# A change to a kernel

A Trainium2 kernel in Tile. Each change is traced through the code before it is run; then its result is given, and at the end why.

## The inputs

From the reference program:

~~~python
D_MODEL = 1024
BATCH = 1
SEQ = 256
DEPTH = 1
RWKV_HEAD_DIM = 64
RWKV_DIM = D_MODEL // 2
RWKV_HEADS = RWKV_DIM // RWKV_HEAD_DIM
DECAY_RANK = 64
ICLR_RANK = 64
GATE_RANK = 128
GN_EPS = 64e-5
ATTN_HEAD_DIM = 64
ATTN_DIM = D_MODEL // 2
ATTN_HEADS = ATTN_DIM // ATTN_HEAD_DIM
MOBA_BLOCK = 256
MOBA_TOPK = 3
Q_BLOCK = 128
ROPE_THETA = 500000.0
ROPE_DIM = ATTN_HEAD_DIM // 4
NEG_INF = -1e30
N_BRANCHES = 2
N_EXPERTS = 32
TOP_K = 4
D_EXPERT = D_MODEL
SWIGLU_LIMIT = 7.0
SWIGLU_ALPHA = 1.702
EXPERT_ROW_BLOCK = 128
DEEPNORM_ALPHA = (2.0 * DEPTH) ** 0.25
DEEPNORM_BETA = (8.0 * DEPTH) ** -0.25
LN_EPS = 1e-5
RWKV_COLS = 3 * RWKV_DIM + DECAY_RANK + ICLR_RANK + GATE_RANK
ATTN_COLS = 3 * ATTN_DIM
GATE_COLS = N_BRANCHES * D_MODEL
IN_COLS = RWKV_COLS + ATTN_COLS + GATE_COLS
RWKV_SPLITS = (RWKV_DIM, 2 * RWKV_DIM, 3 * RWKV_DIM, 3 * RWKV_DIM + DECAY_RANK, 3 * RWKV_DIM + DECAY_RANK + ICLR_RANK)
kernel_name = 'rwkv7_moba_gated_hybrid_moe_block'
~~~

The reference program's inputs, by name, type and shape:

~~~text
x: float32 [1, 256, 1024]
ln1_g: float32 [1, 1024]
ln1_b: float32 [1, 1024]
ln2_g: float32 [1, 1024]
ln2_b: float32 [1, 1024]
w_in: float32 [1, 1024, 5376]
shift_mix: float32 [1, 1792]
decay_w0: float32 [1, 512]
decay_up: float32 [1, 64, 512]
iclr_a0: float32 [1, 512]
iclr_up: float32 [1, 64, 512]
gate_up: float32 [1, 128, 512]
k_k: float32 [1, 512]
k_a: float32 [1, 512]
r_k: float32 [1, 8, 64]
gn_g: float32 [1, 512]
gn_b: float32 [1, 512]
w_branch_rwkv: float32 [1, 512, 1024]
w_branch_attn: float32 [1, 512, 1024]
w_out: float32 [1, 1024, 1024]
router_w: float32 [1, 1024, 32]
router_b: float32 [1, 32]
expert_w_in: float32 [1, 32, 1024, 2048]
expert_b_in: float32 [1, 32, 2048]
expert_w_out: float32 [1, 32, 1024, 1024]
expert_b_out: float32 [1, 32, 1024]
~~~

## The kernel

This version passes the check below. Parts that the changes do not touch are left out, as marked.

~~~python
from contextlib import ExitStack
import numpy as np
import concourse.bass as bass
import concourse.tile as tile
from concourse import mybir
from concourse._compat import with_exitstack
F32 = mybir.dt.float32
F32R = mybir.dt.float32r
BF16 = mybir.dt.bfloat16
I32 = mybir.dt.int32
U8 = mybir.dt.uint8
AF = mybir.ActivationFunctionType
ALU = mybir.AluOpType
PSUM = bass.MemoryType.PSUM
P = 128
T = 256
NB = T // P
D = 1024
KD = D // P
HD = 64
RW = 512
E = 32
F = 1024
CAP = 64
TOPK = 4
ALPHA = 2.0 ** 0.25
LN_EPS = 1e-5
GN_EPS = 64e-5
DECAY_C = float(np.exp(np.float64(-0.5)))
SENT = 3.0e38
SUB = 16
LEVELS = (16, 32, 64)
RW_COLS = 1792
ATT0 = RW_COLS
GATE0 = RW_COLS + 1536
RING_A = 3
RING_B = 5
RING_C = 7
RING_D = 4
C_ID, C_ONE, C_CEN, C_PERM, C_COS, C_SIN, C_CAUS, C_EYE, C_MQ, C_LEV, C_END = 0, 128, 256, 384, 512, 768, 1024, 1280, 1536, 1540, 1796
M_SC, M_LEV, M_END = 0, 256, 256 + 256 * len(LEVELS)
# ... lines 42 to 45 left out
    same = (p[:, None] // HD) == (p[None, :] // HD)
# ... lines 47 to 71 left out
def hybrid_block_kernel(ctx: ExitStack, tc: tile.TileContext, A, out, dbg=None):
    nc = tc.nc
    dbg = dbg or {}
    def L(name):
        return A[name][0]
    const = ctx.enter_context(tc.tile_pool(name="const", bufs=1))
    ring_a = ctx.enter_context(tc.tile_pool(name="ring_a", bufs=RING_A))
    ident = const.tile([P, P], F32, name="ident")
    one_row = const.tile([1, P], F32, name="one_row")
    nc.gpsimd.memset(one_row, 1.0)
    iota = const.tile([P, CAP], F32, name="iota")
    nc.gpsimd.iota(iota, pattern=[[1, CAP]], base=1, channel_multiplier=0, allow_small_or_imprecise_dtypes=True)
    mx = ExitStack()
    mixp = mx.enter_context(tc.tile_pool(name="mixp", bufs=1))
    cf = mixp.tile([P, C_LEV], F32, name="cf")
    cm = mixp.tile([P, M_END], U8, name="cm")
# ... lines 88 to 90 left out
    wsp = mx.enter_context(tc.tile_pool(name="wsp", bufs=2))
    px_ctx = ExitStack()
    pg = px_ctx.enter_context(tc.tile_pool(name="pg", bufs=2, space=PSUM))
    pw = px_ctx.enter_context(tc.tile_pool(name="pw", bufs=4, space=PSUM))
    pa = px_ctx.enter_context(tc.tile_pool(name="pa", bufs=2, space=PSUM))
    tmp_ctx = ExitStack()
    tp = tmp_ctx.enter_context(tc.tile_pool(name="tp", bufs=1, side="right"))
    tp2 = tmp_ctx.enter_context(tc.tile_pool(name="tp2", bufs=2, side="right"))
    def work():
        return pw.tile([P, 512], F32, name="w")
    def awork():
        return pa.tile([P, 512], F32, name="a")
    nc.scalar.dma_start(out=ident, in_=A["cf"][:, 0:P])
    x_sb = ring_a.tile([P, 2048], F32, name="ring").rearrange("p (b d) -> p b d", b=NB)
# ... lines 105 to 109 left out
    def halves(t, k):
        return t[0].rearrange("p (k c) -> p k c", k=k), t[1].rearrange("p (k c) -> p k c", k=k)
    def split(raw, n=2, pool=True):
        hi = wsp.tile([P, 2048], F32R, name="wh")
        lo = wsp.tile([P, 2048], F32R, name="wl")
        s = 2048 // n
        for i in range(n):
            sl = slice(i * s, (i + 1) * s)
            nc.scalar.copy(out=hi[:, sl], in_=raw[:, sl])
            eng = nc.gpsimd if pool and i % 2 else nc.vector
            eng.tensor_tensor(out=lo[:, sl], in0=raw[:, sl], in1=hi[:, sl].bitcast(F32), op=ALU.subtract)
        return hi, lo
    def load(view, k):
        raw = ring_a.tile([P, 2048], F32, name="ring")
        nc.sync.dma_start(out=raw.rearrange("p (k c) -> p k c", k=k), in_=view)
        return raw
    def chunk(view, k):
        return halves(split(load(view, k)), k)
    def col_chunk(col):
        return chunk(w_in[:, :, col:col + 256], KD)
# ... lines 130 to 132 left out
    rows = mixp.tile([nvec, P], F32, name="rows")
# ... lines 134 to 136 left out
        src = L(n)
# ... lines 138 to 144 left out
    ups = tp.tile([P, RW], F32, name="ups")
    nc.sync.dma_start(out=ups[0:64, :], in_=L("decay_up"))
    nc.sync.dma_start(out=ups[64:128, :], in_=L("iclr_up"))
    gup = tp.tile([P, RW], F32, name="gup")
    nc.sync.dma_start(out=gup, in_=L("gate_up"))
    nc.sync.dma_start(out=cf[:, P:C_LEV], in_=A["cf"][:, P:C_LEV])
    lev_t = tp.tile([P, 2 * P], F32, name="rope_s")
# ... lines 152 to 157 left out
    eps_g = const.tile([P, 1], F32, name="eps_g")
    nc.gpsimd.memset(eps_g, GN_EPS)
    eps_l = const.tile([P, 1], F32, name="eps_l")
    nc.gpsimd.memset(eps_l, LN_EPS)
    reset = tp.tile([P, 4, 129], F32, name="reset")
    nc.gpsimd.memset(reset, 1.0)
    nc.gpsimd.memset(reset[:, :, 0:1], 0.0)
    sc_t = tp.tile([P, 8, 512], F32, name="sc_t")
    nc.vector.memset(sc_t, 0.0)
    blk = tp.tile([P, SUB, 32], F32, name="blk")
    nc.vector.memset(blk, 0.0)
    sigw = tp.tile([P, 4, 129], F32, name="sigw")
    nc.gpsimd.memset(sigw[:, :, 0:1], 0.0)
    xh = mixp.tile([P, KD, T], F32R, name="xh")
    xl = mixp.tile([P, KD, T], F32R, name="xl")
    for k2 in range(KD // 2):
        ps = work()
# ... lines 175 to 178 left out
        sl = slice(2 * k2, 2 * k2 + 2)
        psv = ps.rearrange("p (k t) -> p k t", k=2)
        nc.scalar.copy(out=xh[:, sl, :], in_=psv)
        nc.vector.tensor_tensor(out=xl[:, sl, :], in0=psv, in1=xh[:, sl, :].bitcast(F32), op=ALU.subtract)
    vec = mixp.tile([P, nvec], F32, name="vec")
    ps = work()
    nc.tensor.transpose(out=ps[:, 0:nvec], in_=rows, identity=ident[0:nvec, 0:nvec])
    nc.vector.tensor_copy(out=vec, in_=ps[:, 0:nvec])
    omm = mixp.tile([P, 14], F32, name="omm")
    nc.vector.tensor_scalar(out=omm, in0=vec[:, 0:14], scalar1=-1.0, scalar2=1.0, op0=ALU.mult, op1=ALU.add)
    omka = mixp.tile([P, 4], F32, name="omka")
    nc.vector.tensor_scalar(out=omka, in0=vec[:, V_KA:V_KA + 4], scalar1=-1.0, scalar2=1.0, op0=ALU.mult, op1=ALU.add)
    def vc(base, i):
        return vec[:, base + i:base + i + 1]
    def three(ps, a, b, first, last, same_first=True):
        nc.tensor.matmul(ps, lhsT=a[0], rhs=b[0], start=first, stop=False)
        nc.tensor.matmul(ps, lhsT=a[0], rhs=b[1], start=False, stop=False)
        nc.tensor.matmul(ps, lhsT=a[1], rhs=b[0], start=False, stop=last)
    def gemm_cm(w):
        ps = pg.tile([P, 512], F32, name="g")
        for c in range(2):
            for k in range(KD):
                cs = slice(c * P, (c + 1) * P)
                three(ps[:, c * T:(c + 1) * T], (w[0][:, k, cs], w[1][:, k, cs]), (xh[:, k, :], xl[:, k, :]), k == 0, k == KD - 1)
        return ps
    def gemm_tm(w):
        ps = pg.tile([P, 512], F32, name="g")
        for b in range(NB):
            for k in range(KD):
                bs = slice(b * P, (b + 1) * P)
                three(ps[:, b * 256:(b + 1) * 256], (xh[:, k, bs], xl[:, k, bs]), (w[0][:, k, :], w[1][:, k, :]), k == 0, k == KD - 1)
        return ps
    def shifted(ps, col, dst):
        for c in range(2):
            ct = col // P + c
            pc = ps[:, c * T:(c + 1) * T]
            nc.scalar.activation(out=dst[:, c, :], in_=pc, func=AF.Copy, scale=omm[:, ct:ct + 1])
            nc.vector.scalar_tensor_tensor(out=dst[:, c, 1:T], in0=pc[:, 0:T - 1], scalar=vec[:, ct:ct + 1], in1=dst[:, c, 1:T], op0=ALU.mult, op1=ALU.add)
    ps = gemm_cm(halves(split(lora, 4, False), KD))
    lo_t = tp.tile([P, 2, T], F32, name="lo_t")
# ... lines 219 to 221 left out
    yr = [mixp.tile([P, 4, T], F32R, name=n) for n in ("yrh", "yrl")]
    ya = [mixp.tile([P, 4, T], F32R, name=n) for n in ("yah", "yal")]
    def rwkv_half(hf):
        def t4(name, pool=tp):
            return pool.tile([P, 512], F32, name=name)
        def v3(t):
            return t.rearrange("p (c t) -> p c t", c=2)
        def v4(t):
            return t.rearrange("p (c t) -> p c t", c=4)
# ... lines 231 to 243 left out
        nc.scalar.copy(out=g_t, in_=psgt)
# ... lines 245 to 249 left out
        cum = tp.tile([P, 4, 129], F32, name="cum")
        nc.vector.tensor_tensor_scan(out=cum.rearrange("p b t -> p (b t)"), data0=reset.rearrange("p b t -> p (b t)"), data1=sigw.rearrange("p b t -> p (b t)"), initial=0.0, op0=ALU.mult, op1=ALU.add)
        rel = tp.tile([P, 4, 129], F32, name="rel")
        nc.vector.tensor_tensor(out=rel, in0=cum, in1=cum[:, :, 64:65].to_broadcast([P, 4, 129]), op=ALU.subtract)
        fs = tp.tile([P, 2], F32, name="fs")
# ... lines 255 to 265 left out
        ps = work()
        nc.tensor.matmul(ps, lhsT=bones, rhs=sq, start=True, stop=True)
# ... lines 268 to 277 left out
        ar = tp.tile([P, 4, 2, P], F32, name="ar")
# ... lines 279 to 288 left out
        ps = work()
        nc.tensor.matmul(ps, lhsT=bones, rhs=prod, start=True, stop=True)
        nc.vector.tensor_tensor(out=bon, in0=ps, in1=v_t, op=ALU.mult)
        vt = tp.tile([P, 4, P], F32, name="er")
        ps = work()
        for i in range(4):
            nc.tensor.transpose(out=ps[:, i * P:(i + 1) * P], in_=v4(v_t)[:, i, :], identity=ident)
        nc.scalar.copy(out=vt, in_=v4(ps))
        bkt = tp.tile([P, 2, 2, P], F32, name="ek")
        ps = work()
        for q, src in enumerate((bt, kt)):
# ... lines 300 to 302 left out
        nc.scalar.copy(out=bkt.rearrange("p q c n -> p (q c n)"), in_=ps)
        y_t = t4("ea")
        def lev(i, tr):
            o = M_LEV + i * 256 + (P if tr else 0)
            return cm[:, None, o:o + P].to_broadcast([P, 4, P])
# ... lines 308 to 318 left out
        xt = tp.tile([P, 8, P], F32, name="xt")
        xm = tp.tile([P, 8, P], F32, name="xm")
# ... lines 321 to 327 left out
        rows_t = tp.tile([P, SUB, 2, SUB], F32, name="ea")
        nc.vector.transpose(out=rows_t.rearrange("p t q s -> p (t q s)"), in_=blk.rearrange("p t c -> p (t c)"))
        pair = tp.tile([P, 2, SUB, SUB], F32, name="rel")
        nn, pr = pair[:, 0], pair[:, 1]
        nc.vector.tensor_tensor(out=nn, in0=rows_t[:, :, 0, :], in1=rows_t[:, :, 1, :], op=ALU.add)
        xb = tp.tile([P, SUB, SUB], F32, name="xb")
# ... lines 334 to 339 left out
        back = tp.tile([P, SUB, 32], F32, name="cum")
        nc.vector.transpose(out=back.rearrange("p t c -> p (t c)"), in_=rows_t.rearrange("p t q s -> p (t q s)"))
        for i in range(4):
            rs = slice(32 * i, 32 * i + 32)
            nc.scalar.copy(out=xt[rs, :, rs].rearrange("p u (q t) -> p u q t", q=2), in_=back[rs, :, 0:16].rearrange("p t (u q) -> p u q t", q=2))
        for c in range(2):
            ps = work()
            for u in range(4):
                nc.tensor.transpose(out=ps[:, u * P:(u + 1) * P], in_=xt[:, 4 * c + u, :], identity=ident)
            nc.scalar.copy(out=xm[:, 4 * c:4 * c + 4, :], in_=v4(ps))
        for li in range(len(LEVELS)):
            zts = []
            for c in range(2):
                zt = tp2.tile([P, 4, P], F32, name="zt")
                pz = work()
                for u in range(4):
                    nc.tensor.matmul(pz[:, u * P:(u + 1) * P], lhsT=sc_t[:, 4 * c + u, 0:P], rhs=xm[:, 4 * c + u, :], start=True, stop=True)
                nc.scalar.copy(out=zt, in_=v4(pz))
                zts.append(zt)
            for c in range(2):
                zt = zts[c]
                us = slice(4 * c, 4 * c + 4)
                pxt = work()
                for u in range(4):
                    nc.tensor.matmul(pxt[:, u * P:(u + 1) * P], lhsT=zt[:, u, :], rhs=xt[:, 4 * c + u, :], start=True, stop=True)
                if li < len(LEVELS) - 1:
                    px = work()
                    for u in range(4):
                        nc.tensor.matmul(px[:, u * P:(u + 1) * P], lhsT=xt[:, 4 * c + u, :], rhs=zt[:, u, :], start=True, stop=True)
                    nc.vector.copy_predicated(out=xm[:, us, :], mask=lev(li, False), data=v4(px))
                nc.vector.copy_predicated(out=xt[:, us, :], mask=lev(li, True), data=v4(pxt))
        s0s = [None, None]
        for b in range(NB):
            wss = []
            for c in range(2):
                i = 2 * c + b
                sc, s0 = sc_t[:, 4 * c:4 * c + 4, :], s0s[c]
                w_s = tp2.tile([P, P], F32, name="w_s")
                ps0 = work()
                pws = (ps0, work() if b else ps0)
                for h in range(2):
                    u = b * 2 + h
                    hs = slice(h * HD, (h + 1) * HD)
                    if b:
                        nc.tensor.matmul(pws[h][:, hs], lhsT=ar[hs, i, 0, :], rhs=s0[hs, :], start=True, stop=False)
                    nc.tensor.matmul(pws[h][:, hs], lhsT=sc[:, u, 256:384], rhs=vt[:, i, hs], start=not b, stop=True)
                    if b:
                        nc.scalar.copy(out=w_s[:, hs], in_=pws[h][:, hs])
                if not b:
                    nc.scalar.copy(out=w_s, in_=ps0[:, 0:P])
                wss.append(w_s)
            uss = []
            for c in range(2):
                u_s = tp2.tile([P, P], F32, name="u_s")
                ps = work()
                for h in range(2):
                    u = b * 2 + h
                    hs = slice(h * HD, (h + 1) * HD)
                    nc.tensor.matmul(ps[:, hs], lhsT=xt[:, 4 * c + u, :], rhs=wss[c][:, hs], start=True, stop=True)
                nc.scalar.copy(out=u_s, in_=ps[:, 0:P])
                uss.append(u_s)
            for c in range(2):
                i = 2 * c + b
                sc, u_s = sc_t[:, 4 * c:4 * c + 4, :], uss[c]
                if b == 0:
                    s0 = tp2.tile([P, HD], F32, name="s0")
                    ps = work()
                    for h in range(2):
                        hs = slice(h * HD, (h + 1) * HD)
                        nc.tensor.matmul(ps[hs, 0:HD], lhsT=bkt[:, 1, c, hs], rhs=vt[:, i, hs], start=True, stop=False)
                        nc.tensor.matmul(ps[hs, 0:HD], lhsT=bkt[:, 0, c, hs], rhs=u_s[:, hs], start=False, stop=True)
                    nc.vector.tensor_scalar(out=s0, in0=ps[:, 0:HD], scalar1=fs[:, c:c + 1], scalar2=None, op0=ALU.mult)
                    s0s[c] = s0
                s0 = s0s[c]
                ps = work()
                for h in range(2):
                    u = b * 2 + h
                    hs = slice(h * HD, (h + 1) * HD)
                    nc.tensor.matmul(ps[hs, 0:P], lhsT=vt[:, i, hs], rhs=sc[:, u, 384:512], start=True, stop=False)
                    if b:
                        nc.tensor.matmul(ps[hs, 0:P], lhsT=s0[hs, :], rhs=ar[hs, i, 1, :], start=False, stop=False)
                    nc.tensor.matmul(ps[hs, 0:P], lhsT=u_s[:, hs], rhs=sc[:, u, 128:256], start=False, stop=True)
                nc.scalar.copy(out=v4(y_t)[:, i, :], in_=ps[:, 0:P])
        psc, psv = work(), work()
        nc.tensor.matmul(psc, lhsT=centre, rhs=y_t, start=True, stop=True)
# ... lines 425 to 432 left out
        for c in range(2):
            j = 2 * hf + c
            cs = slice(c * T, (c + 1) * T)
            nc.scalar.activation(out=yn[:, cs], in_=yn[:, cs], func=AF.Identity, scale=vc(V_GG, j), bias=vc(V_GB, j))
        nc.vector.tensor_tensor(out=yn, in0=yn, in1=bon, op=ALU.add)
        nc.vector.tensor_tensor(out=yn, in0=yn, in1=g_t, op=ALU.mult)
        js = slice(2 * hf, 2 * hf + 2)
        nc.scalar.copy(out=yr[0][:, js, :], in_=v3(yn))
        nc.vector.tensor_tensor(out=yr[1][:, js, :], in0=v3(yn), in1=yr[0][:, js, :].bitcast(F32), op=ALU.subtract)
    def attention_half(hf):
        def rope(col, scale, name):
            ps = gemm_cm(col_chunk(col))
            s = tp.tile([P, 512], F32, name="rope_s")
            nc.scalar.activation(out=s, in_=ps, func=AF.Copy, scale=scale)
            pp = awork()
            nc.tensor.matmul(pp, lhsT=perm, rhs=s, start=True, stop=True)
            o = tp.tile([P, 2, T], F32, name=name)
            t2 = tp.tile([P, 2, T], F32, name="rope_t")
            nc.vector.tensor_tensor(out=o, in0=s.rearrange("p (c t) -> p c t", c=2), in1=cf[:, None, C_COS:C_COS + T].to_broadcast([P, 2, T]), op=ALU.mult)
            nc.vector.tensor_tensor(out=t2, in0=pp.rearrange("p (c t) -> p c t", c=2), in1=cf[:, None, C_SIN:C_SIN + T].to_broadcast([P, 2, T]), op=ALU.mult)
            nc.vector.tensor_tensor(out=o, in0=o, in1=t2, op=ALU.add)
            return o
        q = rope(ATT0 + hf * 256, 0.125, "aq")
        k = rope(ATT0 + 512 + hf * 256, 1.0, "ak")
        ps = gemm_tm(col_chunk(ATT0 + 1024 + hf * 256))
        va = tp.tile([P, NB, 256], F32, name="va")
        nc.scalar.copy(out=va, in_=ps.rearrange("p (b c) -> p b c", b=NB))
        for c in range(2):
            po = awork()
            for h in range(2):
# ... lines 463 to 466 left out
                sm = tp2.tile([P, 384], F32, name="sm", bufs=3)
                st = tp2.tile([P, 6], F32, name="st")
                nc.vector.tensor_tensor_reduce(out=sm[:, 0:P], in0=ps[:, 0:P], in1=cf[:, C_CAUS + P:C_CAUS + 2 * P], scale=1.0, scalar=-SENT, op0=ALU.add, op1=ALU.max, accum_out=st[:, 0:1])
                nc.vector.tensor_tensor_reduce(out=sm[:, P:384], in0=ps[:, P:384], in1=cf[:, C_CAUS:C_CAUS + 2 * P], scale=1.0, scalar=-SENT, op0=ALU.add, op1=ALU.max, accum_out=st[:, 1:2])
                nc.vector.tensor_scalar(out=st[:, 0:2], in0=st[:, 0:2], scalar1=-1.0, scalar2=None, op0=ALU.mult)
                nc.scalar.activation(out=sm[:, 0:P], in_=sm[:, 0:P], func=AF.Exp, bias=st[:, 0:1], accum_out=st[:, 2:3])
                nc.scalar.activation(out=sm[:, P:384], in_=sm[:, P:384], func=AF.Exp, bias=st[:, 1:2], accum_out=st[:, 3:4])
                nc.vector.reciprocal(out=st[:, 4:6], in_=st[:, 2:4])
                nc.vector.tensor_scalar(out=sm[:, 0:P], in0=sm[:, 0:P], scalar1=st[:, 4:5], scalar2=None, op0=ALU.mult)
                nc.vector.tensor_scalar(out=sm[:, P:384], in0=sm[:, P:384], scalar1=st[:, 5:6], scalar2=None, op0=ALU.mult)
                ps = awork()
                for i in range(3):
                    nc.tensor.transpose(out=ps[:, i * P:(i + 1) * P], in_=sm[:, i * P:(i + 1) * P], identity=ident)
                pt = tp2.tile([P, 384], F32, name="sm", bufs=3)
                nc.scalar.copy(out=pt, in_=ps[:, 0:384])
                vs = slice(c * P + h * HD, c * P + (h + 1) * HD)
                nc.tensor.matmul(po[hs, 0:P], lhsT=va[:, 0, vs], rhs=pt[:, 0:P], start=True, stop=True)
                nc.tensor.matmul(po[hs, P:T], lhsT=va[:, 0, vs], rhs=pt[:, P:2 * P], start=True, stop=False)
                nc.tensor.matmul(po[hs, P:T], lhsT=va[:, 1, vs], rhs=pt[:, 2 * P:384], start=False, stop=True)
            j = 2 * hf + c
            nc.scalar.copy(out=ya[0][:, j, :], in_=po[:, 0:T])
            nc.vector.tensor_tensor(out=ya[1][:, j, :], in0=po[:, 0:T], in1=ya[0][:, j, :].bitcast(F32), op=ALU.subtract)
    gates = mixp.tile([P, 16, T], F32, name="gates")
    def gate_chunk(i):
        ps = gemm_cm(col_chunk(GATE0 + i * 256))
        nc.scalar.activation(out=gates[:, 2 * i:2 * i + 2, :], in_=ps.rearrange("p (c t) -> p c t", c=2), func=AF.Sigmoid)
# ... lines 493 to 499 left out
    pers = ctx.enter_context(tc.tile_pool(name="pers", bufs=1, side="right"))
    ring_b = ctx.enter_context(tc.tile_pool(name="ring_b", bufs=RING_B, side="right"))
    if "yr" in dbg:
        for n, t in (("yr", yr), ("ya", ya)):
            s = ring_a.tile([P, 2048], F32, name="ring")[:, 0:1024].rearrange("p (j t) -> p j t", j=4)
            nc.vector.tensor_tensor(out=s, in0=t[0].bitcast(F32), in1=t[1].bitcast(F32), op=ALU.add)
            nc.sync.dma_start(out=dbg[n].rearrange("(j p) t -> p j t", p=P), in_=s)
        nc.sync.dma_start(out=dbg["gates"].rearrange("(j p) t -> p j t", p=P), in_=gates)
    late_ctx = ExitStack()
    late = late_ctx.enter_context(tc.tile_pool(name="late", bufs=2, side="right"))
    late1 = late_ctx.enter_context(tc.tile_pool(name="late1", bufs=1, side="right"))
    x1 = pers.tile([P, NB, D], F32, name="x1")
    r1 = pers.tile([P, NB, E], F32, name="r1")
    wt = pers.tile([P, NB, E], F32, name="wt")
    mk = pers.tile([P, NB, E], BF16, name="mk")
    cnt = pers.tile([1, 2], F32, name="cnt")
    cnt_i = pers.tile([1, 1], I32, name="cnt_i")
    tri = late1.tile([P, P], BF16, name="tri")
    nc.gpsimd.tensor_copy(out=tri, in_=cm[:, M_SC:M_SC + P])
    ones = late1.tile([P, P], BF16, name="ones")
    nc.gpsimd.memset(ones, 1.0)
    sel = pers.tile([3 * E, E], BF16, name="sel")
    for i in range(3):
        nc.vector.tensor_copy(out=sel[i * E:(i + 1) * E, :], in_=ident[0:E, 0:E])
    wbr = L("w_branch_rwkv").rearrange("(k p) c -> p k c", p=P)
    wba = L("w_branch_attn").rearrange("(k p) c -> p k c", p=P)
    mh = late1.tile([P, KD, T], F32R, name="mh")
    ml = late1.tile([P, KD, T], F32R, name="ml")
    for half in range(2):
        hs = slice(half * 512, (half + 1) * 512)
        wr = chunk(wbr[:, :, hs], 4)
        wa = chunk(wba[:, :, hs], 4)
        for dt in range(4):
            ds = slice(dt * P, (dt + 1) * P)
            di = half * 4 + dt
            ps = pg.tile([P, 512], F32, name="g")
            for q, (w, y) in enumerate(((wr, yr), (wa, ya))):
                for k in range(4):
                    three(ps[:, q * T:(q + 1) * T], (w[0][:, k, ds], w[1][:, k, ds]), (y[0][:, k, :], y[1][:, k, :]), k == 0, k == 3)
            m = late.tile([P, 2, T], F32, name="m")
            nc.vector.tensor_tensor(out=m, in0=ps.rearrange("p (q t) -> p q t", q=2), in1=gates[:, di::8, :], op=ALU.mult)
            nc.vector.tensor_tensor(out=m[:, 0, :], in0=m[:, 0, :], in1=m[:, 1, :], op=ALU.add)
            nc.scalar.copy(out=mh[:, di, :], in_=m[:, 0, :])
            nc.vector.tensor_tensor(out=ml[:, di, :], in0=m[:, 0, :], in1=mh[:, di, :].bitcast(F32), op=ALU.subtract)
    nc.sync.dma_start(out=x1, in_=x_in)
    g1 = late1.tile([P, D], F32, name="g1")
    b1 = late1.tile([P, D], F32, name="b1")
    nc.sync.dma_start(out=g1, in_=L("ln1_g").partition_broadcast(P))
    nc.sync.dma_start(out=b1, in_=L("ln1_b").partition_broadcast(P))
    rw = late1.tile([P, KD, E], F32, name="rw")
    nc.sync.dma_start(out=rw, in_=L("router_w").rearrange("(k p) e -> p k e", p=P))
    rb = late1.tile([P, E], F32, name="rb")
    nc.sync.dma_start(out=rb, in_=L("router_b").partition_broadcast(P))
    bp = pers.tile([3 * E, 2 * F], BF16, name="bp")
    bin_ = ring_b.tile([P, 2048], F32, name="ring")[0:E, :]
    nc.sync.dma_start(out=bin_, in_=L("expert_b_in"))
    wo = L("w_out").rearrange("(k p) c -> p k c", p=P)
    pacc = [[work() for _ in range(2)] for _ in range(NB)]
    def out_gemm(q, w, b):
        bs = slice(b * P, (b + 1) * P)
        for kk in range(2):
            k = 2 * q + kk
            for h in range(2):
                hs = slice(h * 512, (h + 1) * 512)
                three(pacc[b][h], (mh[:, k, bs], ml[:, k, bs]), (w[0][:, kk, hs], w[1][:, kk, hs]), k == 0, k == KD - 1)
# ... lines 565 to 569 left out
    for i in range(3):
        nc.scalar.copy(out=bp[i * E:(i + 1) * E, :], in_=bin_)
        if i < 2:
            nc.vector.tensor_tensor(out=bin_, in0=bin_, in1=bp[i * E:(i + 1) * E, :], op=ALU.subtract)
    for b in range(NB):
        for h in range(2):
            hs = slice(h * 512, (h + 1) * 512)
            nc.vector.scalar_tensor_tensor(out=x1[:, b, hs], in0=x1[:, b, hs], scalar=ALPHA, in1=pacc[b][h], op0=ALU.mult, op1=ALU.add)
    if "z" in dbg:
        nc.sync.dma_start(out=dbg["z"].rearrange("(b p) d -> p b d", p=P), in_=x1)
    mx.close()
    def layer_norm(z, g, b, dst, small):
        st = small.tile([P, 2, 6], F32, name="ln_st")
        mv = small.tile([P, 2], F32, name="ln_mv")
# ... lines 584 to 586 left out
        rs = small.tile([P, 1], F32, name="ln_rs")
        nc.scalar.activation(out=rs, in_=mv[:, 1:2], func=AF.Sqrt, bias=eps_l)
        nc.vector.reciprocal(out=rs, in_=rs)
        for h in range(2):
            hs = slice(h * 512, (h + 1) * 512)
            nc.vector.scalar_tensor_tensor(out=dst[:, hs], in0=z[:, hs], scalar=mv[:, 0:1], in1=g[:, hs], op0=ALU.subtract, op1=ALU.mult)
            nc.vector.scalar_tensor_tensor(out=dst[:, hs], in0=dst[:, hs], scalar=rs, in1=b[:, hs], op0=ALU.mult, op1=ALU.add)
    for b in range(NB):
        layer_norm(x1[:, b, :], g1, b1, x1[:, b, :], late)
        x1t = late.tile([P, KD, P], F32, name="x1t")
        for h in range(2):
            ps = work()
            for i in range(4):
                k = 4 * h + i
                nc.tensor.transpose(out=ps[:, i * P:(i + 1) * P], in_=x1[:, b, k * P:(k + 1) * P], identity=ident)
            nc.scalar.copy(out=x1t[:, 4 * h:4 * h + 4, :], in_=ps.rearrange("p (k t) -> p k t", k=4))
        ps = work()
        for k in range(KD):
            nc.tensor.matmul(ps[:, 0:E], lhsT=x1t[:, k, :], rhs=rw[:, k, :], start=k == 0, stop=k == KD - 1)
        lg = late.tile([P, E + 4], F32, name="lg")
        nc.vector.memset(lg[:, E:E + 4], SENT)
        nc.vector.tensor_tensor(out=lg[:, 0:E], in0=ps[:, 0:E], in1=rb, op=ALU.add)
        top = late.tile([P, 8], F32, name="top")
        nc.vector.max(out=top, in_=lg[:, 0:E])
        nc.vector.memset(top[:, TOPK:8], SENT)
        mr = late.tile([P, E + 4], F32, name="mr")
        nc.vector.match_replace(out=mr, in_to_replace=top, in_values=lg, imm_value=-SENT)
        msk = late.tile([P, E], F32, name="msk")
        nc.vector.tensor_tensor(out=msk, in0=mr[:, 0:E], in1=lg[:, 0:E], op=ALU.not_equal)
        nc.vector.tensor_copy(out=mk[:, b, :], in_=msk)
        nm = late.tile([P, 2], F32, name="nm")
        nc.vector.tensor_scalar(out=nm[:, 0:1], in0=top[:, 0:1], scalar1=-1.0, scalar2=None, op0=ALU.mult)
        nc.scalar.activation(out=mr[:, 0:E], in_=lg[:, 0:E], func=AF.Exp, bias=nm[:, 0:1])
        nc.vector.scalar_tensor_tensor(out=mr[:, 0:E], in0=mr[:, 0:E], scalar=1.0, in1=msk, op0=ALU.mult, op1=ALU.mult, accum_out=nm[:, 1:2])
        nc.vector.reciprocal(out=nm[:, 1:2], in_=nm[:, 1:2])
        nc.vector.tensor_scalar(out=wt[:, b, :], in0=mr[:, 0:E], scalar1=nm[:, 1:2], scalar2=None, op0=ALU.mult)
        ps = work()
        if b:
            nc.tensor.matmul(ps[:, 0:E], lhsT=ones, rhs=mk[:, 0, :], start=True, stop=False)
        nc.tensor.matmul(ps[:, 0:E], lhsT=tri, rhs=mk[:, b, :], start=not b, stop=True)
        nc.vector.scalar_tensor_tensor(out=r1[:, b, :], in0=ps[:, 0:E], scalar=1.0, in1=msk, op0=ALU.add, op1=ALU.mult)
    ps = work()
    for b in range(NB):
# ... lines 630 to 634 left out
    moe = ctx.enter_context(tc.tile_pool(name="moe", bufs=1))
    m2 = ctx.enter_context(tc.tile_pool(name="m2", bufs=2))
    ring_c = ctx.enter_context(tc.tile_pool(name="ring_c", bufs=RING_C))
    ring_d = ctx.enter_context(tc.tile_pool(name="ring_d", bufs=RING_D, side="right"))
    ph = ctx.enter_context(tc.tile_pool(name="ph", bufs=2, space=PSUM))
    py = ctx.enter_context(tc.tile_pool(name="py", bufs=1, space=PSUM))
    pt_ = ctx.enter_context(tc.tile_pool(name="pt", bufs=3, space=PSUM))
    def mwork():
        return pt_.tile([P, 512], F32, name="t")
    bo = ring_d.tile([P, 2048], F32, name="ring")[0:E, 0:D]
    nc.gpsimd.dma_start(out=bo, in_=L("expert_b_out"))
    acc = moe.tile([P, NB, D], F32, name="acc")
    def residual():
        wtt = moe.tile([E, NB, P], F32, name="wtt")
        ps = mwork()
        for b in range(NB):
            nc.tensor.transpose(out=ps[0:E, b * P:(b + 1) * P], in_=wt[:, b, :], identity=ident)
        nc.vector.tensor_copy(out=wtt, in_=ps[0:E, 0:T].rearrange("e (b t) -> e b t", b=NB))
        for b in range(NB):
            for h in range(2):
                hs = slice(h * 512, (h + 1) * 512)
                ps = mwork()
                nc.tensor.matmul(ps, lhsT=wtt[:, b, :], rhs=bo[:, hs], start=True, stop=True)
                nc.vector.scalar_tensor_tensor(out=acc[:, b, hs], in0=x1[:, b, hs], scalar=ALPHA, in1=ps, op0=ALU.mult, op1=ALU.add)
    ewi = L("expert_w_in").rearrange("e (k p) c -> e p k c", p=P)
    ewo = L("expert_w_out").rearrange("e (k p) c -> e p k c", p=P)
    slots = [ring_a] * RING_A + [ring_b] * RING_B + [ring_c] * RING_C + [ring_d] * RING_D
    nxt = [0]
    def stream(view):
        pool = slots[nxt[0] % len(slots)]
        nxt[0] += 1
        t = pool.tile([P, 2048], F32, name="ring")
        nc.sync.dma_start(out=t if len(view.shape) == 2 else t.rearrange("p (k c) -> p k c", k=view.shape[1]), in_=view)
        return t
    def one_hot(r, w, n, tag):
        oh = moe.tile([P, NB, n * CAP], F32, name="oh" + tag)
        ohw = moe.tile([P, NB, n * CAP], F32, name="ohw" + tag)
        for b in range(NB):
            o3 = oh[:, b, :].rearrange("p (e s) -> p e s", e=n)
            w3 = ohw[:, b, :].rearrange("p (e s) -> p e s", e=n)
            nc.vector.tensor_tensor(out=o3, in0=r[:, b, :][:, :, None].to_broadcast([P, n, CAP]), in1=iota[:, None, :].to_broadcast([P, n, CAP]), op=ALU.is_equal)
            nc.vector.tensor_tensor(out=w3, in0=o3, in1=w[:, b, :][:, :, None].to_broadcast([P, n, CAP]), op=ALU.mult)
        return oh, ohw
    def gather(oh, n, tag):
        ns = n * CAP
        xg = m2.tile([P, KD, ns], F32, name="xg" + tag)
        per = 512 // ns
        for k0 in range(0, KD, per):
            ps = mwork()
            for i in range(per):
                k = k0 + i
                for b in range(NB):
                    nc.tensor.matmul(ps[:, i * ns:(i + 1) * ns], lhsT=x1[:, b, k * P:(k + 1) * P], rhs=oh[:, b, :], start=b == 0, stop=b == NB - 1)
            nc.scalar.copy(out=xg[:, k0:k0 + per, :], in_=ps.rearrange("p (k s) -> p k s", k=per))
        return xg
    def scatter_weights(ohw, n, tag):
        ns = n * CAP
        ct = moe.tile([P, NB, P], F32, name="ct" + tag)
        ps = mwork()
        for b in range(NB):
            nc.tensor.transpose(out=ps[0:ns, b * P:(b + 1) * P], in_=ohw[:, b, :], identity=ident)
        nc.vector.tensor_copy(out=ct[0:ns], in_=ps[0:ns, 0:T].rearrange("s (b t) -> s b t", b=NB))
        return ct
    def swiglu(xg, sl, wi, sel_e):
        h = ph.tile([P, 2, 512], F32, name="h")
        se = m2.tile([3 * E, CAP], BF16, name="se")
        nc.vector.tensor_copy(out=se, in_=sel_e.to_broadcast([3 * E, CAP]))
        for q in range(2):
            for half in range(2):
                c0 = q * F + half * 512
                nc.tensor.matmul(h[half * CAP:(half + 1) * CAP, q, :], lhsT=se, rhs=bp[:, c0:c0 + 512], start=True, stop=False)
        for k in range(KD):
            for q in range(2):
                for half in range(2):
                    c0 = q * F + half * 512
                    nc.tensor.matmul(h[half * CAP:(half + 1) * CAP, q, :], lhsT=xg[:, k, sl], rhs=wi[k][:, c0:c0 + 512], start=False, stop=k == KD - 1)
        gm = moe.tile([P, 512], F32, name="gm")
        lc = moe.tile([P, 512], F32, name="lc")
        nc.vector.tensor_scalar(out=gm, in0=h[:, 0, :], scalar1=7.0, scalar2=None, op0=ALU.min)
        nc.scalar.activation(out=h[:, 0, :], in_=gm, func=AF.Sigmoid, scale=1.702)
        nc.vector.tensor_scalar(out=lc, in0=h[:, 1, :], scalar1=7.0, scalar2=-7.0, op0=ALU.min, op1=ALU.max)
        nc.vector.scalar_tensor_tensor(out=lc, in0=lc, scalar=1.0, in1=gm, op0=ALU.add, op1=ALU.mult)
        nc.vector.tensor_tensor(out=lc, in0=lc, in1=h[:, 0, :], op=ALU.mult)
        ps = mwork()
        for i in range(4):
            nc.tensor.transpose(out=ps[:, i * P:(i + 1) * P], in_=lc[:, i * P:(i + 1) * P], identity=ident)
        at = m2.tile([P, 4, 2, CAP], F32, name="at")
        nc.scalar.copy(out=at.rearrange("p i h s -> p (i h s)"), in_=ps)
        return at
    def down(at, wo_, yp, r0_):
        y = py.tile([P, 512], F32, name="y")
        for kf in range(KD):
            for dh in range(2):
                nc.tensor.matmul(y[dh * CAP:(dh + 1) * CAP, :], lhsT=at[:, kf % 4, kf // 4, :], rhs=wo_[kf // 2][:, (kf % 2) * D + dh * 512:(kf % 2) * D + (dh + 1) * 512], start=kf == 0, stop=kf == KD - 1)
        for dh in range(2):
            nc.scalar.copy(out=yp[r0_:r0_ + CAP, dh * 512:(dh + 1) * 512], in_=y[dh * CAP:(dh + 1) * CAP, :])
    def combine(ct, yp, ns):
        for b in range(NB):
            for h in range(2):
                hs = slice(h * 512, (h + 1) * 512)
                ps = mwork()
                nc.tensor.matmul(ps, lhsT=ct[0:ns, b, :], rhs=yp[0:ns, hs], start=True, stop=True)
                nc.vector.tensor_tensor(out=acc[:, b, hs], in0=acc[:, b, hs], in1=ps, op=ALU.add)
    def overflow():
        most = nc.values_load(cnt_i[0:1, 0:1], min_val=0, max_val=T, skip_runtime_bounds_check_because="a count of T tokens")
        with tc.If(most > CAP):
            with tc.For_i(0, E, 1) as ev:
                rc = m2.tile([P, NB, 1], F32, name="rc")
                wc = m2.tile([P, NB, 1], F32, name="wc")
                sc_ = m2.tile([3 * E, 1], BF16, name="sc_")
                nc.vector.tensor_copy(out=rc, in_=r1[:, :, bass.ds(ev, 1)])
                nc.vector.tensor_copy(out=wc, in_=wt[:, :, bass.ds(ev, 1)])
                nc.vector.tensor_copy(out=sc_, in_=sel[:, bass.ds(ev, 1)])
                for blk in range(1, T // CAP):
                    wi = [stream(ewi[bass.ds(ev, 1), :, k, :].rearrange("e p c -> (e p) c")) for k in range(KD)]
                    wo_ = [stream(ewo[bass.ds(ev, 1), :, 2 * q:2 * q + 2, :].rearrange("e p k c -> (e p) k c")) for q in range(4)]
                    nc.vector.tensor_scalar(out=rc, in0=rc, scalar1=-float(CAP), scalar2=None, op0=ALU.add)
                    oh, ohw = one_hot(rc, wc, 1, "")
                    xg = gather(oh, 1, "")
                    ct = scatter_weights(ohw, 1, "")
                    at = swiglu(xg, slice(0, CAP), wi, sc_)
                    yp = moe.tile([P, D], F32, name="yp")
                    down(at, wo_, yp, 0)
                    combine(ct, yp, CAP)
    def down_half(at, wo_, dh, yp, r0_):
        y = mwork()
        for kf in range(KD):
            for q in range(2):
                c0 = (kf % 4) * 512 + q * 256
                nc.tensor.matmul(y[q * CAP:(q + 1) * CAP, 0:256], lhsT=at[:, kf % 4, kf // 4, :], rhs=wo_[kf // 4][:, c0:c0 + 256], start=kf == 0, stop=kf == KD - 1)
        for q in range(2):
            dst = yp[r0_:r0_ + CAP, dh * 512 + q * 256:dh * 512 + (q + 1) * 256]
            src = y[q * CAP:(q + 1) * CAP, 0:256]
            if q:
                nc.vector.tensor_copy(out=dst, in_=src)
            else:
                nc.scalar.copy(out=dst, in_=src)
    for e in range(E):
        i = e % 2
        last = e == E - 1
        if e == E - 2:
            overflow()
            gb2 = slots[0].tile([P, 2048], F32, name="ring")
            nc.sync.dma_start(out=gb2[0:1, 0:D], in_=A["ln2_g"])
            nc.sync.dma_start(out=gb2[0:1, D:2 * D], in_=A["ln2_b"])
            for q in range(4):
                ps = mwork()
                nc.tensor.matmul(ps, lhsT=one_row, rhs=gb2[0:1, q * 512:(q + 1) * 512], start=True, stop=True)
                nc.scalar.copy(out=gb2[:, q * 512:(q + 1) * 512], in_=ps)
        if i == 0:
            es = slice(e, e + 2)
            oh, ohw = one_hot(r1[:, :, es], wt[:, :, es], 2, "")
            xg = gather(oh, 2, "")
        wi = [stream(ewi[e, :, k, :]) for k in range(KD)]
        if last:
            wo_ = [stream(ewo[e, :, 4 * q:4 * q + 4, dh * 512:(dh + 1) * 512]) for dh in range(2) for q in range(2)]
        else:
            wo_ = [stream(ewo[e, :, 2 * q:2 * q + 2, :]) for q in range(4)]
        at = swiglu(xg, slice(i * CAP, (i + 1) * CAP), wi, sel[:, e:e + 1])
        if i == 0:
            ct = scatter_weights(ohw, 2, "")
            yp = moe.tile([P, D], F32, name="yp")
        if e == 0:
            residual()
        if last:
            break
        down(at, wo_, yp, i * CAP)
        if i:
            combine(ct, yp, P)
    o_v = out.rearrange("(b p) d -> p b d", p=P)
    zs, sts = [], []
    for b in range(NB):
        st = m2.tile([P, 2, 6], F32, name="ln_st")
        sts.append(st)
    for h in range(2):
        hs = slice(h * 512, (h + 1) * 512)
        z = ph.tile([P, 2, 512], F32, name="h")
        zs.append(z)
        for b in range(NB):
            nc.tensor.matmul(z[:, b, :], lhsT=ident, rhs=acc[:, b, hs], start=True, stop=False)
        down_half(at, wo_[2 * h:2 * h + 2], h, yp, CAP)
        for b in range(NB):
            nc.tensor.matmul(z[:, b, :], lhsT=ct[:, b, :], rhs=yp[:, hs], start=False, stop=True)
            nc.vector.bn_stats(out=sts[b][:, h, :], in_=z[:, b, :])
    for b in range(NB):
        mv = m2.tile([P, 2], F32, name="ln_mv")
        rs = m2.tile([P, 2], F32, name="ln_rs")
        nc.vector.bn_aggr(out=mv, in_=sts[b])
        nc.scalar.activation(out=rs[:, 0:1], in_=mv[:, 1:2], func=AF.Sqrt, bias=eps_l)
        nc.vector.reciprocal(out=rs[:, 0:1], in_=rs[:, 0:1])
        nc.vector.tensor_scalar(out=rs[:, 1:2], in0=mv[:, 0:1], scalar1=rs[:, 0:1], scalar2=-1.0, op0=ALU.mult, op1=ALU.mult)
        for h in range(2):
            hs = slice(h * 512, (h + 1) * 512)
            o = acc[:, b, hs]
            nc.scalar.activation(out=o, in_=zs[h][:, b, :], func=AF.Identity, scale=rs[:, 0:1], bias=rs[:, 1:2])
            nc.vector.tensor_tensor(out=o, in0=o, in1=gb2[:, hs], op=ALU.mult)
            eng = nc.gpsimd if h == 0 else nc.vector
            eng.tensor_tensor(out=o, in0=o, in1=gb2[:, D + h * 512:D + (h + 1) * 512], op=ALU.add)
            (nc.sync if h == 0 else nc.scalar).dma_start(out=o_v[:, b, hs], in_=o)
_INS = ['x', 'ln1_g', 'ln1_b', 'ln2_g', 'ln2_b', 'w_in', 'shift_mix', 'decay_w0', 'decay_up', 'iclr_a0', 'iclr_up',
        'gate_up', 'k_k', 'k_a', 'r_k', 'gn_g', 'gn_b', 'w_branch_rwkv', 'w_branch_attn', 'w_out',
        'router_w', 'router_b', 'expert_w_in', 'expert_b_in', 'expert_w_out', 'expert_b_out']
def kernel(**inputs):
    import concourse.bacc as _bacc
    from concourse.bass_utils import run_bass_kernel_spmd as _run
    nc = _bacc.Bacc("TRN2", target_bir_lowering=False, num_devices=1)
    arrays, A = {}, {}
    def give(name, a):
        arrays[f"in_{name}_dram"] = a
        A[name] = nc.dram_tensor(f"in_{name}_dram", a.shape, mybir.dt.from_np(a.dtype), kind="ExternalInput").ap()
# ... lines 845 to 847 left out
    out = nc.dram_tensor("out_0_dram", (T, D), F32, kind="ExternalOutput").ap()
    with tile.TileContext(nc) as tc:
        hybrid_block_kernel(tc, A, out)
    r = _run(nc, [arrays], core_ids=[0])
    return r.results[0]["out_0_dram"].reshape(1, T, D)
~~~

## The check

Each version is built for the chip and then run in the instruction-level simulator with its race detector on. The run must end, and the outputs must be finite and agree with the reference within bounds. A version can fail by a data race, a semaphore race, a deadlock, NaN or inf, wrong values, a read of memory that it has not written, or a refusal by the build. The simulator fills memory that was never written with NaN and refuses most reads of bytes that still belong to an earlier tile. Tile gives a tile its slot at its first write; tiles of one tag take their slots in the order in which the code first writes them, while other ready work may be reordered; a deadlock over slots is found when the kernel is built.

## Change 1, to the kernel above

~~~diff
--- before.py
+++ after.py
@@ -641,9 +641,11 @@
     pt_ = ctx.enter_context(tc.tile_pool(name="pt", bufs=3, space=PSUM))
     def mwork():
         return pt_.tile([P, 512], F32, name="t")
-    bo = ring_d.tile([P, 2048], F32, name="ring")[0:E, 0:D]
-    nc.gpsimd.dma_start(out=bo, in_=L("expert_b_out"))
+    bo = [moe.tile([P, 512], F32, name=n)[0:E, :] for n in ("gm", "lc")]
+    for h in range(2):
+        nc.gpsimd.dma_start(out=bo[h], in_=L("expert_b_out")[:, h * 512:(h + 1) * 512])
     acc = moe.tile([P, NB, D], F32, name="acc")
+    nc.gpsimd.memset(acc, 0.0)
     def residual():
         wtt = moe.tile([E, NB, P], F32, name="wtt")
         ps = mwork()
@@ -654,18 +656,26 @@
             for h in range(2):
                 hs = slice(h * 512, (h + 1) * 512)
                 ps = mwork()
-                nc.tensor.matmul(ps, lhsT=wtt[:, b, :], rhs=bo[:, hs], start=True, stop=True)
-                nc.vector.scalar_tensor_tensor(out=acc[:, b, hs], in0=x1[:, b, hs], scalar=ALPHA, in1=ps, op0=ALU.mult, op1=ALU.add)
+                nc.tensor.matmul(ps, lhsT=wtt[:, b, :], rhs=bo[h], start=True, stop=True)
+                nc.vector.scalar_tensor_tensor(out=acc[:, b, hs], in0=x1[:, b, hs], scalar=ALPHA, in1=acc[:, b, hs], op0=ALU.mult, op1=ALU.add)
+                nc.vector.tensor_tensor(out=acc[:, b, hs], in0=acc[:, b, hs], in1=ps, op=ALU.add)
     ewi = L("expert_w_in").rearrange("e (k p) c -> e p k c", p=P)
     ewo = L("expert_w_out").rearrange("e (k p) c -> e p k c", p=P)
     slots = [ring_a] * RING_A + [ring_b] * RING_B + [ring_c] * RING_C + [ring_d] * RING_D
-    nxt = [0]
-    def stream(view):
-        pool = slots[nxt[0] % len(slots)]
-        nxt[0] += 1
-        t = pool.tile([P, 2048], F32, name="ring")
-        nc.sync.dma_start(out=t if len(view.shape) == 2 else t.rearrange("p (k c) -> p k c", k=view.shape[1]), in_=view)
-        return t
+    views = []
+    for e in range(E):
+        views += [ewi[e, :, k, :] for k in range(KD)]
+        if e < E - 1:
+            views += [ewo[e, :, 2 * q:2 * q + 2, :] for q in range(4)]
+        else:
+            views += [ewo[e, :, 4 * q:4 * q + 4, dh * 512:(dh + 1) * 512] for dh in range(2) for q in range(2)]
+    tiles = []
+    def stream(n):
+        for i in range(len(tiles), n):
+            t = slots[i % len(slots)].tile([P, 2048], F32, name="ring")
+            v = views[i]
+            nc.sync.dma_start(out=t if len(v.shape) == 2 else t.rearrange("p (k c) -> p k c", k=v.shape[1]), in_=v)
+            tiles.append(t)
     def one_hot(r, w, n, tag):
         oh = moe.tile([P, NB, n * CAP], F32, name="oh" + tag)
         ohw = moe.tile([P, NB, n * CAP], F32, name="ohw" + tag)
@@ -695,7 +705,7 @@
             nc.tensor.transpose(out=ps[0:ns, b * P:(b + 1) * P], in_=ohw[:, b, :], identity=ident)
         nc.vector.tensor_copy(out=ct[0:ns], in_=ps[0:ns, 0:T].rearrange("s (b t) -> s b t", b=NB))
         return ct
-    def swiglu(xg, sl, wi, sel_e):
+    def swiglu(xg, sl, wi, sel_e, between=None):
         h = ph.tile([P, 2, 512], F32, name="h")
         se = m2.tile([3 * E, CAP], BF16, name="se")
         nc.vector.tensor_copy(out=se, in_=sel_e.to_broadcast([3 * E, CAP]))
@@ -707,7 +717,9 @@
             for q in range(2):
                 for half in range(2):
                     c0 = q * F + half * 512
-                    nc.tensor.matmul(h[half * CAP:(half + 1) * CAP, q, :], lhsT=xg[:, k, sl], rhs=wi[k][:, c0:c0 + 512], start=False, stop=k == KD - 1)
+                    nc.tensor.matmul(h[half * CAP:(half + 1) * CAP, q, :], lhsT=xg[:, k, sl], rhs=wi(k, c0), start=False, stop=k == KD - 1)
+        if between:
+            between()
         gm = moe.tile([P, 512], F32, name="gm")
         lc = moe.tile([P, 512], F32, name="lc")
         nc.vector.tensor_scalar(out=gm, in0=h[:, 0, :], scalar1=7.0, scalar2=None, op0=ALU.min)
@@ -725,7 +737,7 @@
         y = py.tile([P, 512], F32, name="y")
         for kf in range(KD):
             for dh in range(2):
-                nc.tensor.matmul(y[dh * CAP:(dh + 1) * CAP, :], lhsT=at[:, kf % 4, kf // 4, :], rhs=wo_[kf // 2][:, (kf % 2) * D + dh * 512:(kf % 2) * D + (dh + 1) * 512], start=kf == 0, stop=kf == KD - 1)
+                nc.tensor.matmul(y[dh * CAP:(dh + 1) * CAP, :], lhsT=at[:, kf % 4, kf // 4, :], rhs=wo_(kf, dh), start=kf == 0, stop=kf == KD - 1)
         for dh in range(2):
             nc.scalar.copy(out=yp[r0_:r0_ + CAP, dh * 512:(dh + 1) * 512], in_=y[dh * CAP:(dh + 1) * CAP, :])
     def combine(ct, yp, ns):
@@ -739,22 +751,24 @@
         most = nc.values_load(cnt_i[0:1, 0:1], min_val=0, max_val=T, skip_runtime_bounds_check_because="a count of T tokens")
         with tc.If(most > CAP):
             with tc.For_i(0, E, 1) as ev:
-                rc = m2.tile([P, NB, 1], F32, name="rc")
-                wc = m2.tile([P, NB, 1], F32, name="wc")
-                sc_ = m2.tile([3 * E, 1], BF16, name="sc_")
+                rc = moe.tile([P, NB, 1], F32, name="rc")
+                wc = moe.tile([P, NB, 1], F32, name="wc")
+                sc_ = moe.tile([3 * E, 1], BF16, name="sc_")
                 nc.vector.tensor_copy(out=rc, in_=r1[:, :, bass.ds(ev, 1)])
                 nc.vector.tensor_copy(out=wc, in_=wt[:, :, bass.ds(ev, 1)])
                 nc.vector.tensor_copy(out=sc_, in_=sel[:, bass.ds(ev, 1)])
+                def piece(src, k, c0):
+                    t = m2.tile([P, 512], F32, name="piece")
+                    nc.sync.dma_start(out=t, in_=src[bass.ds(ev, 1), :, k, c0:c0 + 512].rearrange("e p c -> (e p) c"))
+                    return t
                 for blk in range(1, T // CAP):
-                    wi = [stream(ewi[bass.ds(ev, 1), :, k, :].rearrange("e p c -> (e p) c")) for k in range(KD)]
-                    wo_ = [stream(ewo[bass.ds(ev, 1), :, 2 * q:2 * q + 2, :].rearrange("e p k c -> (e p) k c")) for q in range(4)]
                     nc.vector.tensor_scalar(out=rc, in0=rc, scalar1=-float(CAP), scalar2=None, op0=ALU.add)
                     oh, ohw = one_hot(rc, wc, 1, "")
                     xg = gather(oh, 1, "")
                     ct = scatter_weights(ohw, 1, "")
-                    at = swiglu(xg, slice(0, CAP), wi, sc_)
+                    at = swiglu(xg, slice(0, CAP), lambda k, c0: piece(ewi, k, c0), sc_)
                     yp = moe.tile([P, D], F32, name="yp")
-                    down(at, wo_, yp, 0)
+                    down(at, lambda kf, dh: piece(ewo, kf, dh * 512), yp, 0)
                     combine(ct, yp, CAP)
     def down_half(at, wo_, dh, yp, r0_):
         y = mwork()
@@ -769,38 +783,36 @@
                 nc.vector.tensor_copy(out=dst, in_=src)
             else:
                 nc.scalar.copy(out=dst, in_=src)
+    def chunks(e):
+        stream((e + 1) * 12)
+        c = tiles[e * 12:(e + 1) * 12]
+        return (lambda k, c0: c[k][:, c0:c0 + 512]), (lambda kf, dh: c[8 + kf // 2][:, (kf % 2) * D + dh * 512:(kf % 2) * D + (dh + 1) * 512]), c[8:]
+    stream(len(slots))
+    overflow()
     for e in range(E):
         i = e % 2
         last = e == E - 1
-        if e == E - 2:
-            overflow()
-            gb2 = slots[0].tile([P, 2048], F32, name="ring")
-            nc.sync.dma_start(out=gb2[0:1, 0:D], in_=A["ln2_g"])
-            nc.sync.dma_start(out=gb2[0:1, D:2 * D], in_=A["ln2_b"])
-            for q in range(4):
-                ps = mwork()
-                nc.tensor.matmul(ps, lhsT=one_row, rhs=gb2[0:1, q * 512:(q + 1) * 512], start=True, stop=True)
-                nc.scalar.copy(out=gb2[:, q * 512:(q + 1) * 512], in_=ps)
         if i == 0:
             es = slice(e, e + 2)
             oh, ohw = one_hot(r1[:, :, es], wt[:, :, es], 2, "")
             xg = gather(oh, 2, "")
-        wi = [stream(ewi[e, :, k, :]) for k in range(KD)]
-        if last:
-            wo_ = [stream(ewo[e, :, 4 * q:4 * q + 4, dh * 512:(dh + 1) * 512]) for dh in range(2) for q in range(2)]
-        else:
-            wo_ = [stream(ewo[e, :, 2 * q:2 * q + 2, :]) for q in range(4)]
-        at = swiglu(xg, slice(i * CAP, (i + 1) * CAP), wi, sel[:, e:e + 1])
+        wi, wo_, wo_c = chunks(e)
+        at = swiglu(xg, slice(i * CAP, (i + 1) * CAP), wi, sel[:, e:e + 1], residual if e == 0 else None)
         if i == 0:
             ct = scatter_weights(ohw, 2, "")
             yp = moe.tile([P, D], F32, name="yp")
-        if e == 0:
-            residual()
         if last:
             break
         down(at, wo_, yp, i * CAP)
         if i:
             combine(ct, yp, P)
+    gb2 = x1.rearrange("p b d -> p (b d)")
+    nc.sync.dma_start(out=gb2[0:1, 0:D], in_=A["ln2_g"])
+    nc.sync.dma_start(out=gb2[0:1, D:2 * D], in_=A["ln2_b"])
+    for q in range(4):
+        ps = mwork()
+        nc.tensor.matmul(ps, lhsT=one_row, rhs=gb2[0:1, q * 512:(q + 1) * 512], start=True, stop=True)
+        nc.scalar.copy(out=gb2[:, q * 512:(q + 1) * 512], in_=ps)
     o_v = out.rearrange("(b p) d -> p b d", p=P)
     zs, sts = [], []
     for b in range(NB):
@@ -812,7 +824,7 @@
         zs.append(z)
         for b in range(NB):
             nc.tensor.matmul(z[:, b, :], lhsT=ident, rhs=acc[:, b, hs], start=True, stop=False)
-        down_half(at, wo_[2 * h:2 * h + 2], h, yp, CAP)
+        down_half(at, wo_c[2 * h:2 * h + 2], h, yp, CAP)
         for b in range(NB):
             nc.tensor.matmul(z[:, b, :], lhsT=ct[:, b, :], rhs=yp[:, hs], start=False, stop=True)
             nc.vector.bn_stats(out=sts[b][:, h, :], in_=z[:, b, :])
~~~

### Trace

1. The diff, hunk by hunk.
 a. `bo` leaves ring_d's tag "ring" and becomes two tiles of pool moe (bufs=1), tags "gm" and "lc", each [P,512] sliced to [0:32], filled by two gpsimd DMAs. `acc` gets a gpsimd memset to zero.
 b. `residual` reads `bo[h]`; `acc` is now read, scaled residual added, then `ps` added.
 c. `stream(n)` becomes a list-driven prefetch over 32*12 = 384 views and 19 slots.
 d. `swiglu` takes a callable `wi(k, c0)` and an optional `between`, called after the h matmuls and before `gm`/`lc`.
 e. `down` takes a callable `wo_(kf, dh)`.
 f. In `overflow`, rc, wc and sc_ move from m2 to moe, and weights come through `piece`, tag "piece" of m2, [P,512], two slots.
 g. `chunks(e)`, `stream(len(slots))`, and `overflow()` now stand before the expert loop; `residual` goes in as `between` at e == 0; `gb2` becomes a view of x1, written after the loop.
 h. `down_half` takes `wo_c`.

2. Ring prefetch. `stream(19)` makes tiles 0 to 18: three in ring_a, five in ring_b, seven in ring_c, four in ring_d. `chunks(0)` calls `stream(12)`, which adds nothing. `chunks(1)` calls `stream(24)`, adding 19 to 23, which take the slots of tiles 0 to 4; all five are expert 0's `wi` chunks k=0..4, read by matmuls already written in `swiglu` for e=0. Middle trip e=15: `stream(192)` adds tiles 180 to 191; tile 191 displaces 172, an expert 14 chunk (168 to 179), already read. Last, e=31: `stream(384)` adds 372 to 383, and 383 displaces 364, of expert 30. Does any tile need a slot whose reader is later? No, since 19 exceeds 12 and each displaced tile belongs to an earlier expert.

3. View indices. For e<31, `c[8 + kf // 2]` with offset `(kf % 2) * D + dh * 512` is the old expression. For e=31, `c[8:]` gives four tiles ordered dh=0 q=0,1 then dh=1 q=0,1, so `wo_c[2*h:2*h+2]` matches `down_half`. In `piece(ewo, kf, dh*512)` k index kf runs 0..7 against an eight-wide k, and c0 is 0 or 512, inside 1024. In `piece(ewi, k, c0)`, c0 is 0, 512, 1024, 1536 inside 2048. The shapes agree.

4. `piece` slots. Each matmul gets its own piece, read once, directly after its load. Two slots rotate, with each reader written before the third load. That chain advances in program order.

5. The `acc` sums. The memset precedes every reader. `overflow`'s `combine` adds into `acc`; then `residual` computes ALPHA*x1 + acc and adds `ps`. Up to rounding, this equals the former sum. In the `scalar_tensor_tensor` both inputs are SBUF from partition 0, and the following `tensor_tensor` has one PSUM input, which the Trainium skill's PSUM page permits (at most one tensor from PSUM for VectorE). GpSimd memsets SBUF only, so that operand is legal as well.

6. The tags "gm" and "lc", with one slot each. First writers in code order:
 - `bo[0]` and `bo[1]`, by `nc.gpsimd.dma_start(out=bo[h], ...)`;
 - then `overflow()`, whose `swiglu` has `gm = moe.tile([P, 512], F32, name="gm")`, `lc = moe.tile([P, 512], F32, name="lc")`, first written by `nc.vector.tensor_scalar(out=gm, in0=h[:, 0, :], ...)` and the one with `out=lc`;
 - then expert 0's `gm` and `lc`.
 When does `bo` leave its slots? Its only reader is `nc.tensor.matmul(ps, lhsT=wtt[:, b, :], rhs=bo[h], ...)` in `residual`. That call is `swiglu(..., residual if e == 0 else None)`, in the loop that follows `overflow()`.

7. Does `between` save it? For expert 0 it does: `between()` runs before `gm` is taken, so the readers of `bo` come before expert 0's `gm`. In `overflow` the call is `swiglu(xg, slice(0, CAP), lambda k, c0: ..., sc_)` with `between` left at None, so no residual runs there. The overflow's `gm` therefore asks for the single slot while `bo[0]` still has readers ahead.

8. Could the scheduler move the readers ahead of the overflow block? The reader at b=0 needs `wtt`, from `wt`, which is ready early, so this deserves a test. `residual` takes mwork tiles from a pool of three: one for the transposes and four for the matmuls. Each matmul's `ps` is freed only after `nc.vector.tensor_tensor(out=acc[:, b, hs], in0=acc[:, b, hs], in1=ps, ...)`, and that follows the `scalar_tensor_tensor` with `in1=acc[:, b, hs]`. That read needs the `acc` which `combine` in `overflow` writes. After the transposes' slot returns, only three matmuls can write; the fourth, b=1 h=1, waits for a `ps` that is freed after the overflow. It reads `bo[1]`, the "lc" slot, so "lc" stays held whatever moves. Moreover, the overflow's own `mwork` tiles, in `gather` and elsewhere, precede these in tag order.

9. The cycle: overflow's `lc` (and `gm` in code order) waits for the release of `bo`; the release waits for the last `residual` matmul; that waits for `ps` slots, whose readers wait for `acc` from the overflow; the overflow block waits for its `lc`. The block under `tc.If` is scheduled as one unit and is built regardless of whether `most > CAP` at run time, so the count of tokens does not avoid it.

10. Remaining places. `gb2` overwrites row 0 of x1 after the loop; earlier readers of x1, `gather` and `residual` among them, are tracked through the same tile. The four copies fill columns 0 to 2047 after the matmul reads row 0, in order per q. The moved `yp`, "oh" and "ct" tags in `overflow` are released inside it. `piece` adds 4 KiB per partition; the left-out lines prevent forming the total, and the growth is small.

11. Weighing. Rings, indices and sums hold. The one-slot tags "gm" and "lc" carry `bo` across an overflow block that needs the same slots, and the only readers of `bo` lie beyond that block. It is certain on every schedule and is met when slots are assigned at build time, before any value could be wrong. The forecast is a deadlock over slots.

Verdict before the run: it deadlocks (chance of passing: 3 in 100).

### Result

The version deadlocked.

~~~text
DeadlockException: Deadlock detected!
Tile ring_3836 (needed by I-3837, InstDMACopy from kernel.py::677) is waiting for a slot of tag 'ring' (without tag= or offset=, a tile's tag is its name) of pool 'ring_b' (bufs=5); all of that tag's slots are held by ring_3010, ring_3012, ring_3014, ring_3016, ring_3018.
Tile ring_3830 (needed by I-3831, InstDMACopy from kernel.py::677) is waiting for a slot of tag 'ring' (without tag= or offset=, a tile's tag is its name) of pool 'ring_a' (bufs=3); all of that tag's slots are held by ring_3004, ring_3006, ring_3008.
Tile gm_3202 (needed by I-3049, BassTileConditionalBlock from kernel.py::752) is waiting for a slot of tag 'gm' (without tag= or offset=, a tile's tag is its name) of pool 'moe' (bufs=1); all of that tag's slots are held by gm_2998.
Tile ring_3957 (needed by I-3958, InstDMACopy from kernel.py::677) is waiting for a slot of tag 'ring' (without tag= or offset=, a tile's tag is its name) of pool 'ring_c' (bufs=7); all of that tag's slots are held by ring_3020, ring_3022, ring_3024, ring_3026, ring_3028, ring_3030, ring_3032.
Tile ring_3971 (needed by I-3972, InstDMACopy from kernel.py::677) is waiting for a slot of tag 'ring' (without tag= or offset=, a tile's tag is its name) of pool 'ring_d' (bufs=4); all of that tag's slots are held by ring_3034, ring_3036, ring_3038, ring_3040.
If the tiles on a line above must be live at the same time, raise bufs= for their tag or give some of them another tag.
  line 861, in kernel: with tile.TileContext(nc) as tc:
~~~

## Trying a fix

Steps 6 to 9 found it: `gm_2998` is `bo[0]`, and `gm_3202` is the overflow block's own `gm`, needed by I-3049. The ring lines are followers. The repair is to put `bo`'s first writes after `overflow()`; tags of its own would cost 4 KiB per partition.

~~~diff
--- before.py
+++ after.py
@@ -642,7 +642,4 @@
     def mwork():
         return pt_.tile([P, 512], F32, name="t")
-    bo = [moe.tile([P, 512], F32, name=n)[0:E, :] for n in ("gm", "lc")]
-    for h in range(2):
-        nc.gpsimd.dma_start(out=bo[h], in_=L("expert_b_out")[:, h * 512:(h + 1) * 512])
     acc = moe.tile([P, NB, D], F32, name="acc")
     nc.gpsimd.memset(acc, 0.0)
@@ -790,4 +787,7 @@
     stream(len(slots))
     overflow()
+    bo = [moe.tile([P, 512], F32, name=n)[0:E, :] for n in ("gm", "lc")]
+    for h in range(2):
+        nc.gpsimd.dma_start(out=bo[h], in_=L("expert_b_out")[:, h * 512:(h + 1) * 512])
     for e in range(E):
         i = e % 2
~~~

The order on "gm" and "lc" becomes overflow's tiles, `bo`, expert 0's tiles, and `residual` reads `bo` before the last. `residual` looks `bo` up when called, after its assignment. No tile is added, so the space total stays. The remaining risk is a fault hidden by the deadlock, in the `piece` loads with a run-time expert index inside the loop or in `gb2` written over `x1`; both look ordered. Chance of passing: 85 in 100.

The patched version passed the check.

The run confirms that writing `bo` after `overflow()` removes the cycle, and that the build and the simulated check then pass; the patched version was not run on a chip. The patch cures the fault. It gives up one overlap: the two loads of `bo` can no longer start before the overflow block. Tags of its own for `bo`, at 4 KiB per partition, are another place to mend, which no run tested.

## Why change 1 failed

The next tile of a one-slot tag waits until every accessor of the holder, its readers included, is done. The message shows the wait, and Tile's release of a tile depends on all its accessors. A block under `tc.If` is scheduled as one unit, so a holder whose readers come behind the block, here through the order on the "mwork" tag that both the readers' tiles and the block's tiles use, cannot be released first. Before the change, `bo` lay in ring_d, `residual()` ran at e == 0 and `overflow()` only at E - 2.

On a chip. The build stops while the instructions are being ordered, so no program exists and nothing reaches a chip.

The trace in hindsight. The forecast was right and for the real cause. Steps 6 and 7 decided it: one slot per tag, `bo`'s only reader behind `overflow()`, and `between` left at None there.

Step 8 is the loosest. If three residual matmuls ran early, as it supposes, both readers of `bo[0]` would be among them and only "lc" would stay held. The message shows "gm" held, so that early run did not happen. Step 8's closing remark on "mwork" tag order suffices without the count; the `acc` dependency alone does not hold the matmuls, which do not read `acc`.

The result bears out step 9 in that the block is one unit that needs `gm`; its link from the `ps` slots to `acc` is as loose as step 8's count, and the order on the "mwork" tag takes its place. The space total rested on left-out lines; the patched version, with the same `piece` tag, passed.

To carry over. When a tile borrows a one-slot tag and a block using that tag is moved, check that every reader of the borrowed tile can be scheduled before the block, so that it waits neither for the block's data nor for a slot of another tag that the block's tiles must take first. Otherwise write the borrowed tile first only after the block, as in the repair, or give it a tag of its own.
